# Stick-breaking attention and gated recurrence with output projection and layer norm

A Trainium2 kernel in Tile, and a series of changes to it. Each change is traced through the code, then its result is given.

The first phase projects the tokens on TensorE with high and low float32r parts, runs the recurrence as interleaved generator chains, and stores q, k, v and gate rows to DRAM. The second phase walks 160 attention units: `z_part` makes scores and ScalarE sigmoids, `s_part` scans the keep factors on VectorE, `t_part` transposes the weights into `wh` tiles, and `c_part` multiplies them with the values into `po`. Each step has two halves, each opening with `run_later`, which issues the closures queued in `later`, and ending with a `tick` and a credit that advances a guest generator. From step 0 the guest is the sample attention up to step `NS` and the output projection with its norm after that. Tile pools bound the live buffers, and dependences follow the order in which the code issues instructions.

## The inputs

The reference program's inputs, by name, type and shape:

~~~text
x_prompt: float32 [1, 2048, 1024]
x_sample: float32 [8, 16, 1024]
cache_k: float32 [1, 8, 8, 1024, 64]
cache_v: float32 [1, 8, 8, 1024, 64]
state_s: float32 [1, 8, 4, 128, 128]
w_in: float32 [1, 1024, 4096]
w_out: float32 [1, 1024, 1024]
lb_logits: float32 [2, 512]
hgrn_norm_g: float32 [1, 512]
ln_g: float32 [1, 1024]
ln_b: float32 [1, 1024]
~~~

## The kernel

This version passes the check below. Parts that the changes do not touch are left out, as marked.

~~~python
from contextlib import ExitStack
import numpy as np
import concourse.bass as bass
import concourse.tile as tile
from concourse import mybir
from concourse._compat import with_exitstack
F32 = mybir.dt.float32
F32R = mybir.dt.float32r
U8 = mybir.dt.uint8
AF = mybir.ActivationFunctionType
ALU = mybir.AluOpType
PSUM = bass.MemoryType.PSUM
DRAM = bass.MemoryType.DRAM
P = 128
DM = 1024
KT = DM // P
T = 2048
NB, TS = 8, 16
PAST = 1024
H, DH = 8, 64
HG, DG = 4, 128
ALPHA = 2.0 ** 0.25
LN_EPS = 1e-5
RMS_EPS = 1e-6
LEVELS = (1, 2, 4, 8, 16, 32, 64)
BLK = 32
C0 = -2
W0 = 3
WL = 3
I0 = 2
PRE = 2
NL = LEVELS.index(BLK)
TW = 384
TX = T + P
CW = 512
PASSES = ((0, 8), (8, 12), (12, 16))
NP = H // 2
HRATE = 1.0
SRATE = 0.9
CRATE = 2
ORATE = 0.9
QA, KA, VA, GA, QH, FH, IH, GH = (512 * i for i in range(8))
def constants():
    i = np.arange(P)
    s, t = i[:, None], i[None, :]
    x = s ^ t
    lev = np.stack([(s < t) & (x >= m) & (x < 2 * m) for m in LEVELS[:NL]] + [s == t], 1)
    f = lambda a: np.ascontiguousarray(a, dtype=np.float32)
    c = {
        "ident": f(s == t),
        "ntri": f(np.where(t < s, 0.0, -2.0 ** 66)),
        "levels": f(lev),
        "tri16": f(np.arange(TS)[None, :] < (i % TS)[:, None]),
        "hmask": f((i // TS)[:, None] == np.arange(H)[None, :]),
    }
    return c
@with_exitstack
def stream_step_kernel(ctx: ExitStack, tc: tile.TileContext, x_prompt, x_sample, cache_k, cache_v, state_s,
# ... lines 59 to 64 left out
    ALLOC = lambda name, bufs=1, **k: tc.tile_pool(name=name, bufs=bufs, **({} if "space" in k and k["space"] == DRAM
# ... lines 66 to 69 left out
    ident = cst.tile([P, P], F32, name="ident")
    dma.dma_start(ident, ident_d)
    identr = cst.tile([P, P], F32R, name="identr")
    ntri = cst.tile([P, P], F32R, name="ntri")
    ones = cst.tile([P, P], F32R, name="ones")
    pool.memset(f32(ones), 1.0)
    lev = cst.tile([P, NL + 1, P], U8, name="lev")
    hmask = cst.tile([P, H], F32, name="hmask")
    qT_d = scr.tile([4, P, TX], F32, name="qT_d")
    kT_d = scr.tile([4, P, TX], F32, name="kT_d")
    gT_d = scr.tile([4, P, TX], F32, name="gT_d")
    zn_d = scr.tile([NB * (TS * H * P + TS)], F32, name="zn_d")
    ks_d = scr.tile([P, 512], F32, name="ks_d")
    vs_d = scr.tile([P, 512], F32, name="vs_d")
    v_d = scr.tile([T, 512], F32, name="v_d")
    mx_d = [scr.tile([P, TX], F32, name=f"mx_d{e}") for e in range(KT)]
    nhalf = cst.tile([P, 4], F32, name="nhalf")
    pool.memset(nhalf, -0.5)
    vecs = cst.tile([P, 12], F32, name="vecs")
    lb = cst.tile([P, HG], F32, name="lb")
    oml = cst.tile([P, HG], F32, name="oml")
    ng = vecs[:, 8:12]
    def copy(eng, dst, src):
        if eng is act:
            act.copy(dst, src)
        elif eng is pool:
            pool.tensor_scalar(dst, src, 1.0, None, ALU.mult)
        else:
            eng.tensor_copy(dst, src)
    def split(eng_hi, eng_lo, hi, lo, src):
        copy(eng_hi, hi, src)
        eng_lo.tensor_tensor(lo, src, f32(hi), ALU.subtract)
    late = []
    def defer(fn, n=2):
        late.append([n, fn])
    def tick():
        for d in late:
            d[0] -= 1
        while late and late[0][0] <= 0:
            late.pop(0)[1]()
    def rsqrt(dst, src, scale, eps):
        pool.tensor_scalar(dst, src, scale, eps, ALU.mult, ALU.add)
        pool.tensor_tensor(dst, dst, nhalf[:, :dst.shape[1]], ALU.pow)
    def bc(ap, n):
        return ap.unsqueeze(2).to_broadcast([ap.shape[0], ap.shape[1], n])
    LZ = 3
    LS = 2
    SB = 2 * LZ + 2
    PB = 4
    GO = 1
    jobs = [(p, b0, b1) for b0, b1 in PASSES for p in range(NP)]
    units = []
    first = {}
    for job, (p, b0, b1) in enumerate(jobs):
        first[job] = len(units)
        for qb in range(b0, b1):
            first.setdefault((p, qb // 4), len(units))
            nk = (qb + 1) * P
            for lo in range((nk - 1) // CW * CW, -1, -CW):
                units.append((job, qb, lo, min(lo + CW, nk), lo + CW >= nk, lo == 0))
    NU = len(units)
    NS = 90
    CB = 2
    SH0 = pool
    SH1 = dve
    KE = pool
    WE = dve
    SE = dve
    Ks, Vs, Qs, Gs, Os, U = {}, {}, {}, {}, {}, {}
    todo = {}
    later, later2, later3 = [], [], []
    def at(step, fn):
        todo.setdefault(max(step, -LZ - 9), []).append(fn)
    def load_k(job, i):
        p, b0, b1 = jobs[job]
        c = (b1 - 1) // 8 - i
        if c < 0:
            return
        if i == 0:
            Ks[job] = (stk if job else wn).tile([P, T], F32, name="kst", tag="kst" if job else "wh")
        cs = slice(c * 1024, min((c + 1) * 1024, b1 * P))
        dma.dma_start(Ks[job][:, cs], kT_d[p][:, cs])
    def load_v(job, i):
        p, b0, b1 = jobs[job]
        c = (b1 - 1) // 8 - i
        if c < 0:
            return
        if i == 0:
            Vs[job] = stk.tile([P, 16, P], F32, name="vst", tag="vst")
        v0, v1 = c * 8, min((c + 1) * 8, b1)
        dma.dma_start(Vs[job][:, v0:v1], v_d[v0 * P:v1 * P, p * P:(p + 1) * P].rearrange("(b p) c -> p b c", p=P))
    def load_q(p, g):
        if p == g == 0:
            Qs["pre"] = wn.tile([P, 2, 512], F32, name="qr", tag="wl")
        q = Qs["pre"][:, g] if p == 0 and g < 2 else qk.tile([P, 512], F32, name="qr", tag="qr", bufs=3)
        dma.dma_start(q, qT_d[p][:, g * 512:(g + 1) * 512])
        Qs[(p, g)] = q
    hg_ctx, wn_ctx = ExitStack(), ExitStack()
    wn = wn_ctx.enter_context(ALLOC("wn", side="right"))
    with ExitStack() as ph:
        E = lambda *a, **k: ph.enter_context(ALLOC(*a, **k))
        R = lambda *a, **k: hg_ctx.enter_context(ALLOC(*a, side="right", **k))
# ... lines 172 to 178 left out
        st = [[stp.tile([P, P], F32, name=f"st{h}_{j}") for j in range(3)] for h in range(HG)]
# ... lines 180 to 184 left out
        TILES = {0: [(0, 384), (384, 384), (768, 384)], 1: [(0, 384), (384, 384), (768, 256)]}
        def tok0(half, t):
            return T if half == 0 and t >= 1024 else half * 1024 + t
        def spans(half, t0, n):
            if half == 0 and t0 + n > 1024:
                return [(0, t0, 1024 - t0), (1024 - t0, T, t0 + n - 1024)]
            return [(0, half * 1024 + t0, n)]
        A = [(KA, 0), (QA, 0), (VA, 0), (GA, 0), (VA, 2), (KA, 1), (QA, 1), (GA, 1),
# ... lines 193 to 209 left out
        def load_raw(upto):
            while nload[0] < len(loads) and nload[0] < upto:
# ... lines 212 to 214 left out
                if wide(sec):
                    r = wp.tile([P, 4, 2 * P], F32, name="wr", tag="wr")
                    dma.dma_start(r, w_in[0][c * 512:(c + 1) * 512, c0:c0 + 2 * P].rearrange("(k p) c -> p k c", p=P))
                else:
                    r = wp.tile([P, KT, P], F32, name="wr", tag="wr")
# ... lines 220 to 226 left out
        def split_w(i):
# ... lines 228 to 231 left out
            hi = (wn if w else wp).tile([P, KT, m * P], F32R, name="wh", tag="wh", bufs=1 if w else 2)
            lo = (wn if w else wp).tile([P, KT, m * P], F32R, name="wl", tag="wl", bufs=1 if w else 2)
# ... lines 234 to 243 left out
        def load_x(half, b):
            if b >= (9 if half == 0 else 8) or (half, b) in xraw:
                return
            r = xr.tile([P, DM], F32, name=f"x{half}_{b}", tag="x")
            t = tok0(half, b * P)
            dma.dma_start(r, x_s if t == T else x_prompt[0, t:t + P, :])
            xraw[(half, b)] = r
        def prep_x(half, i):
            t0, n = TILES[half][i]
            xh = xt.tile([P, KT, TW], F32R, name="xh", tag=f"xh{i}")
            xl = xt.tile([P, KT, TW], F32R, name="xl", tag=f"xl{i}")
            xT[i] = xh, xl
            for b in range(t0 // P, (t0 + n) // P):
# ... lines 257 to 259 left out
                for k4 in range(2):
                    ps = pt.tile([P, 4, P], F32, name="xT", tag="pt")
# ... lines 262 to 268 left out
        def pe_T(i, o, n, w):
            (wh, wl), (xh, xl) = w, xT[i]
            for k in range(KT):
                mm(o, wh[:, k], xh[:, k, :n], start=k == 0, stop=False)
                mm(o, wh[:, k], xl[:, k, :n], start=False, stop=False)
                mm(o, wl[:, k], xh[:, k, :n], start=False, stop=k == KT - 1)
                if k in (2, 5):
                    yield
        def pe_N(i, o, b, w):
            (wh, wl), (xh, xl) = w, xT[i]
            ts = slice(b * P, (b + 1) * P)
            for k in range(KT):
                mm(o, xh[:, k, ts], wh[:, k], start=k == 0, stop=False)
                mm(o, xh[:, k, ts], wl[:, k], start=False, stop=False)
                mm(o, xl[:, k, ts], wh[:, k], start=False, stop=k == KT - 1)
                if k == 3:
                    yield
        def silu_to(dst, o, n, scalar=None):
            sg = ev.tile([P, TW], F32, name="sg", tag="sg", bufs=1)
            act.activation(sg[:, :n], o, AF.Sigmoid)
            if scalar is None:
                dve.tensor_tensor(dst, o, sg[:, :n], ALU.mult)
            else:
                dve.scalar_tensor_tensor(dst, o, scalar, sg[:, :n], ALU.mult, ALU.mult)
        def evac_T(half, sec, j, i, o, n, hg):
# ... lines 294 to 302 left out
            else:
                e = ev.tile([P, TW], F32, name="ev", tag="ev", bufs=3)
# ... lines 305 to 313 left out
        def k_natural(half, j, t0, n, e):
            nb = n // P
            ps = pt.tile([P, 4, P], F32, name="kn", tag="pt")
            for b in range(nb):
                nc.tensor.transpose(ps[:, b], e[:, b * P:(b + 1) * P], ident)
            kn = ev.tile([P, 3, P], F32, name="kn", tag="kn")
            act.copy(kn[:, :nb], ps[:, :nb])
            defer(lambda: k_store(half, j, t0, n, kn))
        def k_store(half, j, t0, n, kn):
            for a, c, m in spans(half, t0, n):
                b0, bn = a // P, m // P
                if c == T:
                    dma.dma_start(ks_d[:, j * P:(j + 1) * P], kn[:, b0])
                    continue
                for hh in range(2):
                    dma.dma_start(k_prompt[0, 0, 2 * j + hh, c:c + m].rearrange("(b p) d -> p b d", p=P),
                                  kn[:, b0:b0 + bn, hh * DH:(hh + 1) * DH])
        def evac_N(half, sec, j, i, b, o, hg):
            t = TILES[half][i][0] + b * P
            if sec == IH:
                for c in range(2):
                    dve.tensor_copy(hg[c][:, t // P], o[:, c * P:(c + 1) * P])
                return
            vt = ev.tile([P, 256], F32, name="vt", tag="kn")
            act.copy(vt, o)
            defer(lambda: v_store(j, tok0(half, t), vt))
        def v_store(j, r0, vt):
            if r0 == T:
                dma.dma_start(vs_d[:, j * P:j * P + 256], vt)
                return
            dma.dma_start(v_d[r0:r0 + P, j * P:j * P + 256], vt)
            v3 = vt.rearrange("t (h d) -> t h d", d=DH)
            dma.dma_start(v_prompt[0, 0, 2 * j:2 * j + 4, r0:r0 + P].rearrange("h t d -> t h d"), v3)
        def hgrn(half, h, hg, t0, nch):
# ... lines 348 to 354 left out
            if smp:
                s0 = xr.tile([P, NB, P], F32, name="s0", tag="x")
                dma.dma_start(s0, state_s[0, :, h].rearrange("b d e -> d b e"))
            kS = hw.tile([P, TW], F32, name="kS", tag="kS")[:, :n]
            dve.tensor_scalar(kS, f, -1.0, 1.0, ALU.mult, ALU.add)
            sc = hw.tile([P, 3, P], F32, name="sc", tag="sc")
            dp = hw.tile([P, TW], F32, name="dp", tag="kN")[:, :n]
            dh = hw.tile([P, TW], F32R, name="dh", tag="dh")[:, :n]
            dl = hw.tile([P, TW], F32R, name="dl", tag="dl")[:, :n]
# ... lines 364 to 367 left out
            def scores(k):
                ps = psc.tile([P, 4, P], F32, name="ps", tag="ps")
                for c in range(k):
                    mm(ps[:, c], ch(kS, c), ch(q, c), start=True, stop=True)
                return ps[:, :k]
            tot = f
            tot16 = None
            for li, m in enumerate(LEVELS):
# ... lines 376 to 378 left out
                else:
                    ps = psc.tile([P, 4, P], F32, name="ps", tag="ps")
# ... lines 381 to 384 left out
                def keep_scores():
                    if m < BLK:
                        dve.copy_predicated(sc[:, :k], lev[:, li:li + 1].to_broadcast([P, k, P]), ps)
                        return
                    for s0_ in range(0, P, 2 * m):
                        dve.tensor_copy(sc[s0_:s0_ + m, :k, s0_ + m:s0_ + 2 * m], ps[s0_:s0_ + m, :k, :m])
# ... lines 391 to 397 left out
                nt = hw.tile([P, TW // 2 // m], F32, name=f"tot{m}", tag=f"tot{m}")[:, :nn // (2 * m)]
# ... lines 399 to 407 left out
            ps = psc.tile([P, 4, P], F32, name="ps", tag="ps")[:, :nch]
# ... lines 409 to 411 left out
            pk = pt.tile([P, 4, P], F32, name="pk", tag="pt")
            for c in range(nch):
                nc.tensor.transpose(pk[:, c], ch(kS, c), ident)
            kN = hw.tile([P, 3, P], F32, name="kN", tag="kN")
            act.copy(kN[:, :nch], pk[:, :nch])
            if smp:
                qz = xr.tile([P, NB, P], F32, name="qz", tag="x")
# ... lines 419 to 422 left out
            po = pho.tile([P, 4, P], F32, name="po", tag="po")
            pu = pt.tile([P, 4, P], F32, name="pu", tag="pt")
# ... lines 425 to 427 left out
            tmp = hw.tile([P, 2, P], F32, name="stt", tag="stt")
# ... lines 429 to 448 left out
            ms = hw.tile([P, 4], F32, name="ms", tag="ms")
            mo = hw.tile([P, 3, P], F32, name="mo", tag="mo")
# ... lines 451 to 453 left out
            rs = hw.tile([P, 4], F32, name="rs", tag="rs")
            rsqrt(rs[:, :nch], ms[:, :nch], 1.0 / DG, RMS_EPS)
            yield
            on = hw.tile([P, 3, P], F32, name="on", tag="on", bufs=1)
            dve.tensor_tensor(on[:, :nch], po[:, :nch], bc(rs[:, :nch], P), ALU.mult)
            yield
            pq = pt.tile([P, 4, P], F32, name="pq", tag="pt")
# ... lines 461 to 468 left out
            if smp:
# ... lines 470 to 473 left out
                for b in range(NB):
                    if b % 4 == 0:
                        pb = psc.tile([P, 4, P], F32, name="pb", tag="ps")
# ... lines 477 to 480 left out
        def small():
            levf = xr.tile([P, NB, P], F32, name="levf", tag="x")[:, :NL + 1]
            dma.dma_start(levf, levels_d)
            dma.dma_start(hmask, hmask_d)
            vraw = xr.tile([12, P], F32, name="vraw", tag="x")
            dma.dma_start(vraw[0:8, :], lb_logits.rearrange("r (h p) -> (r h) p", p=P))
            dma.dma_start(vraw[8:12, :], hgrn_norm_g[0].rearrange("(h p) -> h p", p=P))
            nt_raw = xr.tile([P, P], F32, name="nt_raw", tag="x")
# ... lines 489 to 493 left out
            pv = pt.tile([P, 512], F32, name="pv", tag="pt")
            nc.tensor.transpose(pv[:, :12], vraw, ident[:12, :12])
            dve.tensor_copy(vecs, pv[:, :12])
            mx = cst.tile([P, HG], F32, name="lbmx")
            ee = cst.tile([P, 2, HG], F32, name="lbe")
            den = cst.tile([P, HG], F32, name="lbd")
# ... lines 500 to 509 left out
        def step_chain():
            if not chains:
                return False
            g = chains.pop(0)
            done = next(g[1], 0) == 0
            if not done:
                chains.insert(min(1, len(chains)), g)
            return True
        RATE = HRATE
        prep = []
        def run_prep(n):
            while prep and n:
                if next(prep[0], 0) == 0:
                    prep.pop(0)
                else:
                    n -= 1
        def weave(rate):
            tick()
            run_prep(1)
            credit[0] = min(credit[0] + rate, 2.0)
            while credit[0] >= 1.0 and step_chain():
                credit[0] -= 1.0
        def drain(upto):
            while any(c[0] <= upto for c in chains):
                step_chain()
                tick()
        def gen1(g):
            for _ in g:
                yield 1
# ... lines 539 to 549 left out
        for i, (half, sec, j) in enumerate(order):
            hg = None
            if sec == IH:
                drain(4 * half + j - 2)
                for c in range(2):
                    ihs[j + c] = hp.tile([P, 9, P], F32, name="hi", tag="hi", bufs=3)
                hg = [ihs[j], ihs[j + 1]]
            elif sec in (FH, QH, GH):
                if sec == FH:
                    drain(4 * half + j - 2)
                    hgs[j] = {a: hp.tile([P, 3 * TW], F32, name=f"h{a}", tag=f"h{a}") for a in "qfg"}
# ... lines 561 to 572 left out
            for ti, (t0, n) in enumerate(TILES[half]):
                if wide(sec):
                    for b in range(n // P):
                        ps = pp.tile([P, 512], F32, name="pj", tag="pj")
# ... lines 577 to 581 left out
                else:
                    ps = pp.tile([P, 512], F32, name="pj", tag="pj")
                    o = ps[:, :n]
                    for _ in pe_T(ti, o, n, w):
                        weave(RATE)
                    if i == 1 and ti == 0:
                        next(consts, None)
                    for a in pend:
                        k_natural(*a)
                    pend = []
                    kn = evac_T(half, sec, j, ti, o, n, hg)
                    if kn:
                        pend.append(kn)
                    weave(RATE)
                if ti == (i == 0):
                    split_w(i + 1)
                elif ti == 1 and i + 2 < len(order):
                    load_raw(first_load[i + 2] + 2)
                if last:
                    prep.append(gen1(prep_x(1, ti)))
            if i == 0:
                next(consts)
            if sec == GH:
                for t0, n in TILES[half]:
                    chains.append((4 * half + j, gen1(hgrn(half, j, hg, t0, n // P))))
        for a in pend:
            k_natural(*a)
        for _ in range(4):
            tick()
    with ExitStack() as ph:
        E = lambda *a, **k: ph.enter_context(ALLOC(*a, **k))
        stk = E("stk", 2)
        qk = E("qk", 2)
        row = E("row", 2)
        fix = E("fix")
        wtp = E("wtp", 8)
        pz = E("pz", 2, space=PSUM)
        one = []
        smp_ctx = ExitStack()
        skr = smp_ctx.enter_context(ALLOC("skr"))
        tri16 = fix.tile([P, TS], F32, name="tri16")
        dma.dma_start(tri16, tri16_d)
        NK = 4
        keeps = [fix.tile([P, CW + 1], F32, name=f"keep{i}") for i in range(NK)]
        for t in keeps:
            pool.memset(t[:, CW:CW + 1], 1.0)
        SC = DH ** -0.5
        cnt = [0]
        def new_keep(ks):
            cnt[0] += 1
            return ks[cnt[0] % len(ks)]
        def scan(kp, wd, carry, pr):
            kr = kp[:, CW - wd:CW + 1][:, ::-1]
            by = one[0].to_broadcast([P, wd + 1]) if one else kr
            dve.tensor_tensor_scan(pr[:, CW - wd:CW + 1][:, ::-1], kr, by, carry, ALU.mult, ALU.bypass)
        def load_g(p, g):
            gt = qk.tile([P, 512], F32, name="gt", tag="gt", bufs=3)
            dma.dma_start(gt, gT_d[p][:, g * 512:(g + 1) * 512])
            Gs[(p, g)] = gt
        for job, (p, b0, b1) in enumerate(jobs):
            n0 = first[job] - LZ
            for i in range(2):
                if job:
                    at(n0 - 5 + 2 * i, lambda j=job, i=i: load_k(j, i))
                at(n0 + i if job else -99, lambda j=job, i=i: load_v(j, i))
            for g in range(b0 // 4, b1 // 4):
                n1 = first[(p, g)] - LZ
                if job:
                    at(n1 - 4, lambda p=p, g=g: load_q(p, g))
                at(n1 + GO if job else -99, lambda p=p, g=g: load_g(p, g))
        def z_part(u):
            if u >= NU or u < 0:
                return
            job, qb, lo, hi, top, bot = units[u]
            wd = hi - lo
            q, k = Qs[(jobs[job][0], qb // 4)], Ks[job]
            q0 = qb % 4 * P
            zs = [pz.tile([P, CW], F32, name="z", tag="pz") for _ in range(2)]
            if top:
                for z in zs:
                    mm(z[:, wd - P:wd], identr, ntri, start=True, stop=False, skip_group_check=True)
            for a, z in enumerate(zs):
                r = slice(a * DH, (a + 1) * DH)
                mm(z[:, :wd], q[r, q0:q0 + P], k[r, lo:hi], start=not top, stop=True, skip_group_check=True)
            for a, z in enumerate(zs):
                s = row.tile([P, CW], F32, name="s", tag="s", bufs=SB)
                act.activation(s[:, :wd], z[:, :wd], AF.Sigmoid, scale=SC)
                kp = new_keep(keeps)
                if a == 0 or u >= NS:
                    act.activation(kp[:, CW - wd:CW], z[:, :wd], AF.Sigmoid, scale=-SC)
                else:
                    later.append(lambda kp=kp, s=s: KE.tensor_scalar(kp[:, CW - wd:CW], s[:, :wd], -1.0, 1.0,
                                                                     ALU.mult, ALU.add))
                U[(u, a)] = [s, kp]
        def s_part(u, a):
            if u >= NU or u < 0:
                return
            job, qb, lo, hi, top, bot = units[u]
            wd = hi - lo
            s, kp = U[(u, a)]
            pr = row.tile([P, CW + 1], F32, name="pr", tag="pr", bufs=PB)
            scan(kp, wd, 1.0 if top else U[(u - 1, a)][1], pr)
            pool.tensor_tensor(s[:, :wd], s[:, :wd], pr[:, CW - wd + 1:CW + 1], ALU.mult)
            U[(u, a)] = [s, pr[:, CW - wd:CW - wd + 1]]
        WT = {}
        def t_part(u, a):
            if u < 0:
                return
            job, qb, lo, hi, top, bot = units[u]
            nw = hi - lo
            pt_ = pw.tile([P, 512], F32, name="wt", tag="pw")
            th = wtp.tile([P, 512], F32, name="wh", tag="wh")
            for x in range(0, nw, P):
                nc.tensor.transpose(pt_[:, x:x + P], U[(u, a)][0][:, x:x + P], ident)
            copy(act, th[:, :nw], pt_[:, :nw])
            WT[(u, a)] = th
        def c_part(u):
            if u < 0 or u >= NU:
                return
            job, qb, lo, hi, top, bot = units[u]
            p = jobs[job][0]
            if top:
                slot[0] += 1
            o, v, n = po[:, slot[0] % 4], Vs[job], (hi - lo) // P
            th = [WT.pop((u, a), None) for a in range(2)]
            if th[0] is None:
                return
            for x in range(n):
                for a in range(2):
                    r = slice(a * DH, (a + 1) * DH)
                    mm(o[r], v[:, lo // P + x, r], th[a][:, x * P:(x + 1) * P],
                       start=top and x == 0, stop=bot and x == n - 1, skip_group_check=True)
            if bot:
                finish(p, qb, o)
        mos = {}
        slot = [0]
        def finish(p, qb, o):
            gt, e = Gs[(p, qb // 4)], qb % 2
            if e == 0:
                mos[p] = qk.tile([P, 2, P], F32, name="mo", tag="mo", bufs=3)
            mo = mos[p]
            later.append(lambda: dve.tensor_tensor(mo[:, e], o, gt[:, qb % 4 * P:(qb % 4 + 1) * P], ALU.mult))
            def store():
                dma.dma_start(mx_d[p][:, (qb - 1) * P:(qb + 1) * P], mo)
                done.add((p, qb // 2))
            if e:
                defer(store, 4)
        def sample_init():
            dma.dma_start(qs, qT_d[:, :, T:].rearrange("a p t -> p a t"))
# ... lines 731 to 733 left out
            dma.dma_start(vs, vs_d)
            dma.dma_start(gs, gT_d[:, :, T:].rearrange("a p t -> p a t"))
            for t in qbd:
                pool.memset(t, 0.0)
            for _ in range(I0):
                yield
            for g in range(2):
                zn = px.tile([P, 4, P], F32, name="zn", tag="px")
                for i in range(4):
                    a = slice(g * DH, g * DH + DH)
                    mm(zn[:, i], qs[a, i], ks[a, i], start=True, stop=True)
                s = sk.tile([P, CW], F32, name="ss", tag="ss", bufs=2)
                act.activation(s.rearrange("p (h t) -> p h t", t=P), zn, AF.Sigmoid, scale=SC)
                dma.dma_start(zn_d[:P * H * P].rearrange("(p x) -> p x", p=P)[:, g * CW:(g + 1) * CW], s)
            yield
            zv = zn_d.rearrange("(b x) -> b x", b=NB)[:, :TS * H * P].rearrange("b (t x) -> b t x", t=TS)
            for h in range(H):
                o = (h % 2 * 4 + h // 2) * P
                dma.dma_start(snc[h * TS:(h + 1) * TS], zv[:, :, o:o + TS].rearrange("b t s -> t b s"))
            later.append(lambda: pool.tensor_tensor(snc, snc, tri16.unsqueeze(1).to_broadcast([P, NB, TS]), ALU.mult))
        kraws, vraws = {}, {}
        def load_ks(b, c):
            if b >= NB:
                return
            t = skr.tile([P, 4, H, DH], F32, name="kr", tag="kr", bufs=2)
            dma.dma_start(t, cache_k[0, b, :, c * CW:(c + 1) * CW].rearrange("h (p j) d -> p j h d", j=4))
            kraws[(b, c)] = t
        def load_vs(b, c, jh):
            t = sk.tile([P, H, 2, DH], F32, name="vr", tag="vr", bufs=4)
            dma.dma_start(t, cache_v[0, b, :, c * CW:(c + 1) * CW].rearrange(
                "h (p j) d -> p h j d", j=4)[:, :, 2 * jh:2 * jh + 2])
            vraws[(b, c, jh)] = t
        rows = {}
        def sample_k(b, c):
            qb = qbd[b % 2]
            cs = slice(b * TS, (b + 1) * TS)
            if c == 1:
                for a, eng in ((0, act), (1, dve)):
                    copy(eng, qb[a * DH:(a + 1) * DH, :, a * TS:(a + 1) * TS], qs[a * DH:(a + 1) * DH, :, cs])
                sn = sk.tile([P, P], F32, name="sn", tag="sn")
# ... lines 774 to 779 left out
            for p in range(4):
                pk = px.tile([P, 4, P], F32, name="pk", tag="px")
                for j in range(4):
                    nc.tensor.transpose(pk[:, j], kr[:, j, 2 * p:2 * p + 2].rearrange("p h d -> p (h d)"), ident)
                kt = sk.tile([P, 4, P], F32, name="kt", tag="kt", bufs=4)
# ... lines 785 to 788 left out
            zs = px.tile([P, 4, P], F32, name="zs", tag="px")
# ... lines 790 to 792 left out
            s = sk.tile([P, CW], F32, name="ss", tag="ss", bufs=2)
# ... lines 794 to 798 left out
        def row_keep(s, wd, name):
            kp = skeeps[name]
            SE.tensor_scalar(kp[:, CW - wd:CW], s, -1.0, 1.0, ALU.mult, ALU.add)
            return kp
        def row_scan(kp, wd, carry):
            pr = sk.tile([P, CW + 1], F32, name="spr", tag="spr", bufs=2)
            scan(kp, wd, carry, pr)
            return pr
        def w_t(w, nj, tag, bufs):
            pt_ = px.tile([P, 4, P], F32, name="swt", tag="px")
            for j in range(nj):
                nc.tensor.transpose(pt_[:, j], w[:, j], ident)
            wt_ = sk.tile([P, nj, P], F32, name=tag, tag=tag, bufs=bufs)
            copy(act, wt_, pt_[:, :nj])
            return wt_
        so = {}
        def sample_r(b, c):
# ... lines 816 to 822 left out
            if c == 1:
                pn = row_scan(kn, P, 1.0)
                rows["carry"] = pn[:, CW - P:CW - P + 1]
                wn = sk.tile([P, 1, P], F32, name="swn", tag="swn")
# ... lines 827 to 832 left out
            w = sk.tile([P, 4, P], F32, name="sw", tag="sw", bufs=2)
# ... lines 834 to 837 left out
        def sample_v(b, c):
            w = rows.pop("w")
            if c == 1:
                rows["tn"] = w_t(rows.pop("n"), 1, "swN", 1)
            yield
            rows[("t", c)] = w_t(w, 4, "swT", 3)
            yield
            yield
            if c == 1:
                return
            tn, t1, t0 = rows.pop("tn"), rows.pop(("t", 1)), rows.pop(("t", 0))
            blocks = [(tn[:, 0], lambda p: vs[:, p * P:(p + 1) * P])]
            for cc, t in ((1, t1), (0, t0)):
                for j in range(4):
                    v = vraws.pop((b, cc, j // 2)) if j % 2 else vraws[(b, cc, j // 2)]
                    blocks.append((t[:, j], lambda p, v=v, j=j: v[:, 2 * p:2 * p + 2, j % 2]))
            o = so[b] = px.tile([P, P], F32, name="so", tag="px")
            for n, (t, v) in enumerate(blocks):
                for p in range(4):
                    r = slice(32 * p, 32 * p + 32)
                    mm(o[r], t[:, r], v(p), start=n == 0, stop=n == len(blocks) - 1)
                if n in (2, 4, 6):
                    if b + 1 < NB:
                        load_vs(b + 1, 1 if n < 6 else 0, (n // 2 - 1) % 2)
                    yield
            if b + 1 < NB:
                load_vs(b + 1, 0, 1)
            yield
        def sample_o(b):
            om = sk.tile([P, P], F32, name="om", tag="om")
            act.copy(om, so.pop(b))
            yield
            yield
            pse = px.tile([P, 4, 2, TS], F32, name="pse", tag="px")
            nc.tensor.transpose(pse.rearrange("q p a t -> q (p a t)"), om, ident)
            def gate():
                for a in range(2):
                    r = slice(a * DH, (a + 1) * DH)
                    dve.tensor_tensor(ms_[r, :, b * TS:(b + 1) * TS], pse[r, :, a],
                                      gs[r, :, b * TS:(b + 1) * TS], ALU.mult)
            later.append(gate)
            yield
        def all_samples():
            yield from sample_init()
            for c in (1, 0):
                for jh in range(2):
                    load_vs(0, c, jh)
            yield
            seq = [(b, c) for b in range(NB) for c in (1, 0)]
            for n in range(len(seq) + 3):
                live = []
                if n >= 3 and seq[n - 3][1] == 0:
                    live.append(sample_o(seq[n - 3][0]))
                for lag, stage in ((2, sample_v), (1, sample_r), (0, sample_k)):
                    if 0 <= n - lag < len(seq):
                        live.append(stage(*seq[n - lag]))
                while live:
                    live = [g for g in live if next(g, 0) is None]
                    yield
            for p in range(4):
                dma.dma_start(mx_d[p][:, T:], ms_[:, p])
        done = set()
        credit = [0.0]
        def run_later():
            now = later[:]
            later[:], later2[:], later3[:] = later2[:], later3[:], []
            for fn in now:
                fn()
        def run_steps(n0, n1, guest, rate):
            for n in range(n0, n1):
                for fn in todo.pop(n, []):
                    fn()
                for i in range(2):
                    run_later()
                    s_part(n + LS, i)
                    if 0 <= n < NU:
                        t_part(n, i)
                    if i == 1:
                        z_part(n + LZ)
                        if n % CB == 0 or n >= NU:
                            for c in range(n - CB, n):
                                c_part(c)
                    tick()
                    if n >= -LZ:
                        credit[0] += rate
                    while credit[0] >= 1:
                        next(guest, None)
                        credit[0] -= 1
        def last_chains():
            while step_chain():
                yield
        run_steps(-LZ - 9, 0, last_chains(), CRATE)
        while step_chain():
            tick()
        for _ in range(4):
            tick()
        hg_ctx.close()
        pw = E("pw", 2, space=PSUM)
        px = E("px", 2, space=PSUM)
        po = E("pa", 1, space=PSUM).tile([P, 4, P], F32, name="po")
        one.append(E("pone", 1, space=PSUM).tile([P, 1], F32, name="one"))
        dve.memset(one[0], 1.0)
        sk = smp_ctx.enter_context(ALLOC("sk"))
        gs = sk.tile([P, 4, P], F32, name="gs")
        ks = sk.tile([P, 4, P], F32, name="ks")
        vs = sk.tile([P, 512], F32, name="vs")
        snc = sk.tile([P, NB, TS], F32, name="snc")
        ms_ = sk.tile([P, 4, P], F32, name="ms_")
        skeeps = [sk.tile([P, CW + 1], F32, name="skp0"), sk.tile([P, CW + 1], F32, name="skp1")]
        for t in skeeps:
            pool.memset(t[:, CW:], 1.0)
        qs = sk.tile([P, 4, P], F32, name="qs")
        qbd = [sk.tile([P, 4, 32], F32, name=f"qbd{i}") for i in range(2)]
        at(first[1], wn_ctx.close)
        def new_rows(h):
            for src, dst in ((ks_d, k_sample), (vs_d, v_sample)):
                dma.dma_start(dst[0, :, h], src[:, h * DH:(h + 1) * DH].rearrange("(b t) d -> b t d", t=TS))
        for h in range(H):
            at(NS + 4 * h, lambda h=h: new_rows(h))
        guest = all_samples()
        credit[0] = C0
        run_steps(0, NS, guest, SRATE)
        for _ in guest:
            run_later()
        smp_ctx.close()
# ... lines 963 to 966 left out
        woh = wo.tile([P, KT, DM], F32R, name="woh")
        wol = wo.tile([P, KT, DM], F32R, name="wol")
        lng = wo.tile([P, DM], F32, name="lng")
        lnb = wo.tile([P, DM], F32, name="lnb")
        xs_f = x_sample.rearrange("b t d -> (b t) d")
        ysf = y_sample.rearrange("b t d -> (b t) d")
        L = {}
        BLKS = [16] + list(range(16))
        def ready(k):
            return BLKS[k] == 16 or all((p, BLKS[k] // 2) in done for p in range(NP))
        def out_load(k):
            if k >= len(BLKS) or k in L or not ready(k):
                return
            blk = BLKS[k]
            ms = []
            for hf in range(2):
                m = pools[0].tile([P, 4, P], F32, name="mt", tag=f"mt{hf}")
                for e in range(4):
                    dma.dma_start(m[:, e], mx_d[4 * hf + e][:, blk * P:(blk + 1) * P])
                ms.append(m)
            L[k] = {"m": ms}
        def out_x(k):
            if k not in L or "x" in L[k]:
                return
            blk = BLKS[k]
            x = pools[1].tile([P, DM], F32, name="xr", tag="xr", bufs=3)
            dma.dma_start(x, xs_f if blk == 16 else x_prompt[0, blk * P:(blk + 1) * P, :])
            L[k]["x"] = x
        def out_split(k, hf):
            if k not in L or hf in L[k]:
                return
            mh = pools[0].tile([P, 4, P], F32R, name="mh", tag=f"mh{hf}")
            ml = pools[0].tile([P, 4, P], F32R, name="ml", tag=f"ml{hf}")
            split(act, pool, mh, ml, L[k]["m"][hf])
            L[k][hf] = mh, ml
        def out_mm(k, ps, e, cs):
            mh, ml = (t[:, e % 4] for t in L[k][e // 4])
            mm(ps, mh, woh[:, e, cs], start=e == 0, stop=False)
            mm(ps, mh, wol[:, e, cs], start=False, stop=False)
            mm(ps, ml, woh[:, e, cs], start=False, stop=e == KT - 1)
        def add(k, bs, c, cs, ps):
            x = L[k]["x"]
            if k == len(BLKS) - 1:
                add_x(x, bs, c, cs, ps)
            else:
                later.append(lambda: add_x(x, bs, c, cs, ps))
        def out_first():
            raw = {}
            def load(e):
                if e < KT:
                    raw[e] = io.tile([P, DM], F32, name="wor", tag="xr", bufs=3)
                    dma.dma_start(raw[e], w_out[0, e * P:(e + 1) * P, :])
            load(0)
            out_load(0)
            load(1)
            for _ in range(W0):
                yield
            bs = io.tile([P, 2, 6], F32, name="bs", tag="bs")
            ps = [px.tile([P, 512], F32, name="py", tag="px") for _ in range(2)]
            for i in range(2 * KT + WL):
                e, c = divmod(i, 2)
                if e < KT:
# ... lines 1029 to 1033 left out
                    copy(act, h, r)
                    later.append(lambda eng=eng, h=h, l=l, r=r: eng.tensor_tensor(l, r, f32(h), ALU.subtract))
                if i in (0, 2):
                    out_split(0, i // 2)
# ... lines 1038 to 1043 left out
                    out_mm(0, ps[c], e, cs)
                    if e == KT - 1:
                        add(0, bs, c, cs, ps[c])
                if i % 2:
                    yield
            yield
            dma.dma_start(lng, ln_g.to_broadcast([P, DM]))
            dma.dma_start(lnb, ln_b.to_broadcast([P, DM]))
            tails.extend(norm(BLKS[0], L[0]["x"], bs))
        def out_proj():
            yield from out_first()
            for k, blk in list(enumerate(BLKS))[1:]:
                while k not in L:
                    out_load(k)
                    yield
                    yield
                for hf in range(2):
                    if hf not in L[k]:
                        out_split(k, hf)
                        yield
                out_load(k + 1)
                while tails:
                    run_tail()
                    yield
                out_x(k)
                x = L[k]["x"]
                bs = io.tile([P, 2, 6], F32, name="bs", tag="bs")
                for c in range(2):
                    cs = slice(c * 512, (c + 1) * 512)
                    ps = px.tile([P, 512], F32, name="py", tag="px")
                    for e in range(KT):
                        out_mm(k, ps, e, cs)
                        if e % 4 == 3:
                            if c == 1:
                                out_split(k + 1, e // 4)
                            run_tail()
                            run_tail()
                            out_load(k + 1)
                            out_x(k + 1)
                            yield
                    add(k, bs, c, cs, ps)
                tails.extend(norm(blk, x, bs))
            while tails:
                run_tail()
                yield
        tails = []
        def run_tail():
            if tails:
                tails.pop(0)()
        def add_x(x, bs, c, cs, ps):
            dve.scalar_tensor_tensor(x[:, cs], x[:, cs], ALPHA, ps, ALU.mult, ALU.add)
            dve.bn_stats(bs[:, c], x[:, cs])
        def norm(blk, x, bs):
            mv = io.tile([P, 2], F32, name="mv", tag="mv")
            rd = io.tile([P, 1], F32, name="rd", tag="rd")
            def stats():
                dve.bn_aggr(mv, bs)
                rsqrt(rd, mv[:, 1:2], 1.0, LN_EPS)
            def center(cs, eng):
                if eng is dve:
                    dve.scalar_tensor_tensor(x[:, cs], x[:, cs], mv[:, 0:1], lng[:, cs], ALU.subtract, ALU.mult)
                else:
                    dve.tensor_scalar(x[:, cs], x[:, cs], mv[:, 0:1], rd, ALU.subtract, ALU.mult)
                    pool.tensor_tensor(x[:, cs], x[:, cs], lng[:, cs], ALU.mult)
            def shift(cs, eng):
                if eng is dve:
                    dve.scalar_tensor_tensor(x[:, cs], x[:, cs], rd, lnb[:, cs], ALU.mult, ALU.add)
                else:
                    pool.tensor_tensor(x[:, cs], x[:, cs], lnb[:, cs], ALU.add)
            def store(cs):
                dma.dma_start(ysf[:, cs] if blk == 16 else y_prompt[0, blk * P:(blk + 1) * P, cs], x[:, cs])
            h0, h1 = slice(0, 512), slice(512, DM)
            if blk == BLKS[-1]:
                return [stats] + [f for h in (h0, h1) for f in (lambda h=h: center(h, dve), lambda h=h: shift(h, dve),
                                                                lambda h=h: store(h))]
            def both():
                shift(h0, SH0)
                shift(h1, SH1)
            skip = lambda: None
            return [skip, skip, stats, skip, lambda: center(h0, SH0), lambda: center(h1, SH1), both,
                    lambda: store(slice(0, DM))]
        guest = out_proj()
        run_steps(NS, NU + 1, guest, ORATE / 2)
        run_later()
        run_later()
        run_later()
        for _ in range(4):
            tick()
        for _ in guest:
            run_later()
_INS = ["x_prompt", "x_sample", "cache_k", "cache_v", "state_s", "w_in", "w_out", "lb_logits", "hgrn_norm_g",
        "ln_g", "ln_b"]
_OUTS = [(1, T, DM), (NB, TS, DM), (1, 1, H, T, DH), (1, 1, H, T, DH), (1, 1, HG, DG, DG),
         (1, NB, H, TS, DH), (1, NB, H, TS, DH), (1, NB, HG, DG, DG)]
def kernel(**inputs):
    import concourse.bacc as bacc
# ... lines 1140 to 1142 left out
    for name, a in [(n, np.ascontiguousarray(inputs[n])) for n in _INS] + list(constants().items()):
        arrays[f"in_{name}"] = a
        args.append(nc.dram_tensor(f"in_{name}", a.shape, mybir.dt.from_np(a.dtype), kind="ExternalInput").ap())
    for i, shape in enumerate(_OUTS):
        args.append(nc.dram_tensor(f"out_{i}", shape, F32, kind="ExternalOutput").ap())
    with tile.TileContext(nc) as tc:
        stream_step_kernel(tc, *args)
    r = run_bass_kernel_spmd(nc, [arrays], core_ids=[0])
    return tuple(r.results[0][f"out_{i}"] for i in range(len(_OUTS)))
~~~

## The check

Each version is built for the chip and then run in the instruction-level simulator with its race detector on. The run must end, and the outputs must be finite and agree with the reference within bounds. A version can fail by a data race (a PSUM bank conflict among them), a semaphore race, a deadlock, NaN or inf, wrong values, a read of memory that it has not written, or a refusal by the build. The simulator fills memory that was never written with NaN and refuses most reads of bytes that still belong to an earlier tile. Tile gives a tile its slot at its first write; tiles of one tag take their slots in the order in which the code first writes them, while other ready work may be reordered; a deadlock over slots is found when the kernel is built.

## Change 1, to the kernel above

~~~diff
--- before.py
+++ after.py
@@ -25,7 +25,7 @@
 LEVELS = (1, 2, 4, 8, 16, 32, 64)
 BLK = 32
 C0 = -2
-W0 = 3
+W0 = 6
 WL = 3
 I0 = 2
 PRE = 2
@@ -129,7 +129,6 @@
                 units.append((job, qb, lo, min(lo + CW, nk), lo + CW >= nk, lo == 0))
     NU = len(units)
     NS = 90
-    CB = 2
     SH0 = pool
     SH1 = dve
     KE = pool
@@ -614,7 +613,7 @@
         qk = E("qk", 2)
         row = E("row", 2)
         fix = E("fix")
-        wtp = E("wtp", 8)
+        wtp = E("wtp", 4)
         pz = E("pz", 2, space=PSUM)
         one = []
         smp_ctx = ExitStack()
@@ -701,26 +700,23 @@
             job, qb, lo, hi, top, bot = units[u]
             p = jobs[job][0]
             if top:
-                slot[0] += 1
-            o, v, n = po[:, slot[0] % 4], Vs[job], (hi - lo) // P
-            th = [WT.pop((u, a), None) for a in range(2)]
-            if th[0] is None:
-                return
+                Os[p] = pa.tile([P, 512], F32, name="po", tag="po")
+            o, v, n = Os[p], Vs[job], (hi - lo) // P
+            th = [WT.pop((u, a)) for a in range(2)]
             for x in range(n):
                 for a in range(2):
                     r = slice(a * DH, (a + 1) * DH)
-                    mm(o[r], v[:, lo // P + x, r], th[a][:, x * P:(x + 1) * P],
-                       start=top and x == 0, stop=bot and x == n - 1, skip_group_check=True)
+                    mm(o[r, :P], v[:, lo // P + x, r], th[a][:, x * P:(x + 1) * P],
+                       start=top and x == 0, stop=bot and x == n - 1)
             if bot:
-                finish(p, qb, o)
+                finish(p, qb)
         mos = {}
-        slot = [0]
-        def finish(p, qb, o):
-            gt, e = Gs[(p, qb // 4)], qb % 2
+        def finish(p, qb):
+            po, gt, e = Os.pop(p), Gs[(p, qb // 4)], qb % 2
             if e == 0:
                 mos[p] = qk.tile([P, 2, P], F32, name="mo", tag="mo", bufs=3)
             mo = mos[p]
-            later.append(lambda: dve.tensor_tensor(mo[:, e], o, gt[:, qb % 4 * P:(qb % 4 + 1) * P], ALU.mult))
+            later.append(lambda: dve.tensor_tensor(mo[:, e], po[:, :P], gt[:, qb % 4 * P:(qb % 4 + 1) * P], ALU.mult))
             def store():
                 dma.dma_start(mx_d[p][:, (qb - 1) * P:(qb + 1) * P], mo)
                 done.add((p, qb // 2))
@@ -914,9 +910,7 @@
                         t_part(n, i)
                     if i == 1:
                         z_part(n + LZ)
-                        if n % CB == 0 or n >= NU:
-                            for c in range(n - CB, n):
-                                c_part(c)
+                        c_part(n - 1)
                     tick()
                     if n >= -LZ:
                         credit[0] += rate
@@ -934,7 +928,7 @@
         hg_ctx.close()
         pw = E("pw", 2, space=PSUM)
         px = E("px", 2, space=PSUM)
-        po = E("pa", 1, space=PSUM).tile([P, 4, P], F32, name="po")
+        pa = E("pa", 1, space=PSUM)
         one.append(E("pone", 1, space=PSUM).tile([P, 1], F32, name="one"))
         dve.memset(one[0], 1.0)
         sk = smp_ctx.enter_context(ALLOC("sk"))
@@ -1044,9 +1038,7 @@
                     out_mm(0, ps[c], e, cs)
                     if e == KT - 1:
                         add(0, bs, c, cs, ps[c])
-                if i % 2:
-                    yield
-            yield
+                yield
             dma.dma_start(lng, ln_g.to_broadcast([P, DM]))
             dma.dma_start(lnb, ln_b.to_broadcast([P, DM]))
             tails.extend(norm(BLKS[0], L[0]["x"], bs))
~~~

The change gives each query block its own `po` tile from the one-slot pool `pa`, runs `c_part` every step with `wtp` cut to four buffers, and makes `out_first` yield after every piece, with `W0` raised. Two things are to be checked: whether each `po` is read by its gate before the next block's matmuls take the slot, and whether four `wh` slots cover every tile `c_part` has yet to read.

`c_part(n - 1)` runs in the second half of step n. On `bot`, `finish` pops the block's `po` and appends the gate to `later`; `run_later` issues that gate at the start of step n+1. The next `top` can only come in the second half of step n+1, so the first matmul into a new `po` is written after the gate that frees the one slot. Each `po` is a whole bank, and the two values of `a` write partitions 0-63 and 64-127; the Trainium skill's PSUM page limits a `start` clear to the quadrants written, so neither half clears the other.

At step n, `t_part` writes two `wh` tiles. Unit n-1 still holds two, and unit n-2's pair was read by `c_part(n - 2)` in step n-1. That is 2 + 2 = 4, the size of `wtp`, and the matmuls that free a slot stand ahead of the copy that takes it. `run_steps(NS, NU + 1, guest, ORATE / 2)` reaches unit NU-1, so every key is popped once. In `out_first`, 0.45 credits a half allow one slice per `run_later`.

Verdict: it passes the check.

Result: the version passed the check.

## Change 2, on top of change 1

~~~diff
--- before.py
+++ after.py
@@ -1065,10 +1065,9 @@
                     ps = px.tile([P, 512], F32, name="py", tag="px")
                     for e in range(KT):
                         out_mm(k, ps, e, cs)
-                        if e % 4 == 3:
-                            if c == 1:
+                        if e % 2 == 1:
+                            if c == 1 and e % 4 == 3:
                                 out_split(k + 1, e // 4)
-                            run_tail()
                             run_tail()
                             out_load(k + 1)
                             out_x(k + 1)
@@ -1112,10 +1111,10 @@
                 shift(h0, SH0)
                 shift(h1, SH1)
             skip = lambda: None
-            return [skip, skip, stats, skip, lambda: center(h0, SH0), lambda: center(h1, SH1), both,
+            return [skip, stats, skip, skip, lambda: center(h0, SH0), lambda: center(h1, SH1), both,
                     lambda: store(slice(0, DM))]
         guest = out_proj()
-        run_steps(NS, NU + 1, guest, ORATE / 2)
+        run_steps(NS, NU + 1, guest, ORATE)
         run_later()
         run_later()
         run_later()
~~~

The change yields after every two contraction steps in `out_proj` with one `run_tail` each, moves `stats` one place earlier in the list from `norm`, and doubles the guest rate after `NS`. Two things are to be checked: whether the `add_x` calls queued in `later` write all of `bs` before `stats` reads it, and whether `out_load` reads `mx_d` only after the matching stores are issued.

`run_later` opens every half, and the guest follows it. The credit left over is below 1, and `ORATE` adds 0.9, so a half runs at most one guest slice; two slices always have a `run_later` between them. `add` for `c` = 0 is queued at the head of the first of the four slices of `c` = 1. `add` for `c` = 1, `tails.extend` and the first tail, `skip`, can share one slice; `stats` is the second tail and needs the next one. Both `bn_stats` writes are issued by then. The last block calls `add_x` directly, `out_first` yields before its tails are queued, and the closing `for _ in guest` loop calls `run_later` after each slice.

`out_load` returns unless `ready(k)` holds, and `done.add((p, qb // 2))` follows the `dma_start` of the store covering both blocks of the pair. That store runs four ticks after `finish`, behind the gate, which the next `run_later` issues. A faster guest only meets `while k not in L` sooner and yields. Block 16 reads columns that `all_samples` stores before `out_proj()` is created.

Verdict: it passes the check.

Result: the version passed the check.

## Change 3, to the kernel above

~~~diff
--- before.py
+++ after.py
@@ -25,7 +25,7 @@
 LEVELS = (1, 2, 4, 8, 16, 32, 64)
 BLK = 32
 C0 = -2
-W0 = 3
+W0 = 6
 WL = 3
 I0 = 2
 PRE = 2
@@ -920,7 +920,7 @@
                     tick()
                     if n >= -LZ:
                         credit[0] += rate
-                    while credit[0] >= 1:
+                    while credit[0] >= 1 and (i or n < NS):
                         next(guest, None)
                         credit[0] -= 1
         def last_chains():
@@ -1044,9 +1044,7 @@
                     out_mm(0, ps[c], e, cs)
                     if e == KT - 1:
                         add(0, bs, c, cs, ps[c])
-                if i % 2:
-                    yield
-            yield
+                yield
             dma.dma_start(lng, ln_g.to_broadcast([P, DM]))
             dma.dma_start(lnb, ln_b.to_broadcast([P, DM]))
             tails.extend(norm(BLKS[0], L[0]["x"], bs))
@@ -1073,10 +1071,9 @@
                     ps = px.tile([P, 512], F32, name="py", tag="px")
                     for e in range(KT):
                         out_mm(k, ps, e, cs)
-                        if e % 4 == 3:
-                            if c == 1:
+                        if e % 2 == 1:
+                            if c == 1 and e % 4 == 3:
                                 out_split(k + 1, e // 4)
-                            run_tail()
                             run_tail()
                             out_load(k + 1)
                             out_x(k + 1)
~~~

The change raises `W0`, yields more often in `out_first` and `out_proj`, and advances the guest only in the second half of each step from `NS` on. Two things are to be checked: whether each `wol` piece queued in `later` is written before the `out_mm` that reads it, and whether both `add_x` calls of a block are issued before its `stats` reads `bs`.

Each low part is queued by `later.append(...)` in the trip that splits its piece. `range(2 * KT + WL)` makes 19 trips for 16 pieces, which leaves the matmuls three trips behind the splits, and every trip now ends in a `yield`. From `NS` on a step adds 2 x 0.45 = 0.9 credits, spent only when `i` is 1. With less than 1 left over, a step runs at most one slice, so at least two `run_later` calls lie between any two slices of `run_steps`; the closing `for _ in guest` loop calls `run_later` after each slice. The subtraction is issued before the `out_mm` that reads its `wol` piece.

In `out_proj`, `add` for `c` = 0 comes at the head of the first of the four slices of `c` = 1. `add` for `c` = 1 can share its slice with `tails.extend` and the first `skip`; the second `skip` and then `stats` take two more slices. At least two `run_later` calls lie between, so both `bn_stats` writes precede `bn_aggr(mv, bs)`. `while tails` empties the list before the next block's matmuls, so fewer `run_tail` calls there leave nothing behind. The last block calls `add_x` at once.

Verdict: it passes the check.

Result: the version passed the check.

## Change 4, on top of change 3

~~~diff
--- before.py
+++ after.py
@@ -1117,10 +1117,10 @@
                 shift(h0, SH0)
                 shift(h1, SH1)
             skip = lambda: None
-            return [skip, skip, stats, skip, lambda: center(h0, SH0), lambda: center(h1, SH1), both,
+            return [skip, stats, skip, skip, lambda: center(h0, SH0), lambda: center(h1, SH1), both,
                     lambda: store(slice(0, DM))]
         guest = out_proj()
-        run_steps(NS, NU + 1, guest, ORATE / 2)
+        run_steps(NS, NU + 1, guest, ORATE)
         run_later()
         run_later()
         run_later()
~~~

The change moves `stats` one place earlier in the list returned by `norm` and doubles the rate at which `run_steps` credits the guest after `NS`. Two things are to be checked: whether a `run_later` always falls between the `add` that queues `add_x` and the `stats` that reads `bs`, and whether every `wol` piece queued in `later` is written before `out_mm` reads it.

The version it starts from spends credit after `NS` only when `i` is 1, and `run_later` opens each half. A step now adds 2 x 0.9 = 1.8 credits to a remainder below 1, so the `while` can call `next(guest, None)` twice in one half with no `run_later` between: nine slices in five steps, four of the steps with a pair. At a block's end one slice calls `add` for `c` = 1, extends `tails` and runs the single leading `skip`; the next slice runs `stats`.

A block takes 8 tail slices and 8 matmul slices. Sixteen against a pattern of nine moves each block's end two places back, until it lies first in a pair. There `dve.bn_aggr(mv, bs)` is issued while `add_x` still sits in `later`. `bs[:, 0]` has been written, but the bytes of `bs[:, 1]` still belong to an earlier block's `bs`; a chip would average that block's statistics in.

The `wol` place holds: matmuls trail splits by `WL` = 3 trips, and trips two apart fall in different steps.

Verdict: it reads memory that it has not written, or goes out of bounds.

Result: the version read memory that it had not written, or went out of bounds.

~~~text
RuntimeError: Attempt to read data for sbuf tensor bs_17958 (id: 2247) accessed memory that's potentially conflicting with
  - bs_17145 (line 1068, id: 2120)
~~~

## Change 5, to the kernel above

~~~diff
--- before.py
+++ after.py
@@ -25,7 +25,7 @@
 LEVELS = (1, 2, 4, 8, 16, 32, 64)
 BLK = 32
 C0 = -2
-W0 = 3
+W0 = 6
 WL = 3
 I0 = 2
 PRE = 2
@@ -1044,9 +1044,7 @@
                     out_mm(0, ps[c], e, cs)
                     if e == KT - 1:
                         add(0, bs, c, cs, ps[c])
-                if i % 2:
-                    yield
-            yield
+                yield
             dma.dma_start(lng, ln_g.to_broadcast([P, DM]))
             dma.dma_start(lnb, ln_b.to_broadcast([P, DM]))
             tails.extend(norm(BLKS[0], L[0]["x"], bs))
~~~

The change raises `W0` from three to six and makes `out_first` yield after every half-width piece instead of every second one. Two things are to be checked: whether each subtraction queued in `later` writes its `wol` piece before the `out_mm` that reads it, and whether both `add_x` calls for the first block are issued before the `stats` tail reads `bs`.

The subtraction for a `wol` piece is appended to `later` in the trip that splits it. The loop has 2 x 8 + 3 = 19 trips for 16 pieces, so the matmuls trail the splits by `WL` = 3 trips, and each trip is now its own guest slice. From `NS` on a half adds 0.45 credits to a remainder below 1, so it runs at most one slice, after its `run_later`. Slices three trips apart therefore have at least three `run_later` calls between them, and the subtraction is issued ahead of the `out_mm`. The six yields of `W0` only delay the first trip; they come after `load(0)`, `out_load(0)` and `load(1)`.

`add` for `e == KT - 1` queues one `add_x` per `c`, in the last two trips. A `yield` ends each trip, so the next half's `run_later` issues the queued call. Only the slice after the last trip reaches `tails.extend(norm(BLKS[0], L[0]["x"], bs))`, and `stats` is third in that list behind two `skip` entries. Both `bn_stats` writes are issued before `bn_aggr(mv, bs)`.

Verdict: it passes the check.

Result: the version passed the check.

## Change 6, on top of change 5

~~~diff
--- before.py
+++ after.py
@@ -920,7 +920,7 @@
                     tick()
                     if n >= -LZ:
                         credit[0] += rate
-                    while credit[0] >= 1:
+                    while credit[0] >= 1 and (i or n < NS):
                         next(guest, None)
                         credit[0] -= 1
         def last_chains():
@@ -1118,10 +1118,10 @@
                 shift(h0, SH0)
                 shift(h1, SH1)
             skip = lambda: None
-            return [skip, skip, stats, skip, lambda: center(h0, SH0), lambda: center(h1, SH1), both,
+            return [skip, stats, skip, skip, lambda: center(h0, SH0), lambda: center(h1, SH1), both,
                     lambda: store(slice(0, DM))]
         guest = out_proj()
-        run_steps(NS, NU + 1, guest, ORATE / 2)
+        run_steps(NS, NU + 1, guest, ORATE)
         run_later()
         run_later()
         run_later()
~~~

The change advances the guest only in the second half of each step from `NS` on, doubles its credit rate, and moves `stats` one place earlier in the list from `norm`. Two things are to be checked: whether each `wol` piece queued in `later` is written before `out_mm` reads it, and whether `run_later` issues a block's last `add_x` before its `stats` reads `bs`.

Each trip of `out_first` is one slice, and its 19 trips for 16 pieces put the matmuls `WL` = 3 trips behind the queued subtractions. After `NS` a step adds 2 x 0.9 = 1.8 credits, spent only when `i` is 1, so with less than 1 left over a step runs at most two slices. Trips two apart lie in different steps, each with its own `run_later`, so every `wol` piece is written before it is read.

Two slices in one half, however, have no `run_later` between them; nine slices in five steps make four such pairs. A block's end puts `add` for `c` = 1, `tails.extend` and the one leading `skip` into a slice, and `stats` into the next. A block takes 8 tail and 4 matmul slices. Twelve against nine moves the end three places each block, and of any three ends one lies first in a pair. There `dve.bn_aggr(mv, bs)` is issued before the queued `add_x`. `bs[:, 1]` has no write, and its bytes still belong to an earlier `bs`; a chip would use those stale statistics.

Verdict: it reads memory that it has not written, or goes out of bounds.

Result: the version read memory that it had not written, or went out of bounds.

~~~text
RuntimeError: Attempt to read data for sbuf tensor bs_16210 (id: 1973) accessed memory that's potentially conflicting with
  - bs_15082 (line 1024, id: 1793)
~~~
